# A change to a kernel

A Trainium2 kernel in raw Bass for eight cores. Each change is traced through the code before it is run; then its result is given, and at the end why.

## The inputs

From the reference program:

~~~python
D_MODEL = 2048
BATCH = 4
SEQ = 2048
DEPTH = 2
DEC_BATCH = 128
DEC_SEQ = 8
PAST_LEN = 16384
PAGE_SIZE = 128
D_POOL = D_MODEL // 4
D_SCONV = 3 * D_MODEL // 8
D_CCONV = D_MODEL - D_POOL - D_SCONV
POOL_WINDOWS = (2, 4, 8, 16)
N_POOL_GROUPS = len(POOL_WINDOWS)
POOL_GROUP = D_POOL // N_POOL_GROUPS
POOL_BUF = max(POOL_WINDOWS) - 1
SCONV_K = 3
CCONV_K = 31
FFN_CONV_K = 3
D_FF = 5632
D_IN = D_POOL + 3 * D_SCONV + 2 * D_CCONV
EPS = 1e-6
kernel_name = "hybrid_pool_shortconv_conformer_decoder_step"
def setup_inputs(seed: int = 0) -> dict:
    key = jax.random.key(seed)
    ks = jax.random.split(key, 24)
    f32 = jnp.float32
    nrm = lambda k, shape, s: jax.random.normal(k, shape, f32) * s
    return {
        "x_prompt": nrm(ks[0], (BATCH, SEQ, D_MODEL), 1.0),
        "x_sample": nrm(ks[1], (DEC_BATCH, DEC_SEQ, D_MODEL), 1.0),
        "state_pool": nrm(ks[2], (DEPTH, DEC_BATCH, POOL_BUF, D_POOL), 1.0),
        "state_sconv": nrm(ks[3], (DEPTH, DEC_BATCH, SCONV_K - 1, D_SCONV), 1.0),
        "state_cconv": nrm(ks[4], (DEPTH, DEC_BATCH, CCONV_K - 1, D_CCONV), 0.5),
        "state_ffn": nrm(ks[5], (DEPTH, DEC_BATCH, FFN_CONV_K - 1, 2 * D_FF), 1.0),
        "norm1_g": 1.0 + nrm(ks[6], (DEPTH, D_MODEL), 0.02),
        "w_in": nrm(ks[7], (DEPTH, D_MODEL, D_IN), D_MODEL ** -0.5),
        "pool_w": nrm(ks[8], (DEPTH, N_POOL_GROUPS, POOL_GROUP, POOL_GROUP), POOL_GROUP ** -0.5),
        "pool_scale": 1.0 + nrm(ks[9], (DEPTH, D_POOL), 0.02),
        "sconv_w": nrm(ks[10], (DEPTH, SCONV_K, D_SCONV), SCONV_K ** -0.5),
        "cconv_w": nrm(ks[11], (DEPTH, CCONV_K, D_CCONV), CCONV_K ** -0.5),
        "cconv_b": nrm(ks[12], (DEPTH, D_CCONV), 0.02),
        "cconv_norm_g": 1.0 + nrm(ks[13], (DEPTH, D_CCONV), 0.02),
        "w_out": nrm(ks[14], (DEPTH, D_MODEL, D_MODEL), D_MODEL ** -0.5),
        "norm2_g": 1.0 + nrm(ks[15], (DEPTH, D_MODEL), 0.02),
        "w_up": nrm(ks[16], (DEPTH, D_MODEL, 2 * D_FF), D_MODEL ** -0.5),
        "ffn_conv_w": nrm(ks[17], (DEPTH, FFN_CONV_K, 2 * D_FF), FFN_CONV_K ** -0.5),
        "w_down": nrm(ks[18], (DEPTH, D_FF, D_MODEL), D_FF ** -0.5),
        "final_norm_g": 1.0 + nrm(ks[19], (D_MODEL,), 0.02),
    }
~~~

## The kernel

This version passes the check below. Parts that the changes do not touch are left out, as marked.

~~~python
from contextlib import ExitStack
import numpy as np
import concourse.bass as bass
import concourse.mybir as mybir
from concourse.bass_utils import run_bass_kernel_spmd
F32 = mybir.dt.float32
BF16 = mybir.dt.bfloat16
AF = mybir.ActivationFunctionType
ALU = mybir.AluOpType
MUL, ADD, SUB = ALU.mult, ALU.add, ALU.subtract
AX = mybir.AxisListType
D = 2048
DEPTH = 2
SEQ = 2048
D_POOL, D_SC, D_CC = 512, 768, 768
D_FF = 5632
D_IN = 4352
HC = 586
# ... lines 19 to 23 left out
PLAIN = range(40, 44)
DOWNS = [[(0, 20), (20, 24)], [(0, 20), (20, 20)]]
GROUPS = (0, 1, 2, 3, 4, 10, 5, 6, 7, 8, 9)
WORKED = [*UPS[0], *PLAIN, *UPS[1]]
ENDING = WORKED[-1]
F_ROW, NF_ROW = 40, 4
NP = 1072
NS = 128
T = NP + NS
KEEP = 30
W = T - KEEP
LO_GLU, LO_SHORT, LO_POOL = (0, 30), (27, 30), (15, 30)
LO = 30
# ... lines 37 to 77 left out
        taps = np.zeros((32, D_CC), np.float32)
        taps[:31] = inp["cconv_w"][l]
        taps = taps.reshape(8, 4, 6, 4, 32).transpose(1, 4, 2, 0, 3)
# ... lines 81 to 87 left out
    def hit(self, *key):
        self.n += self.step
        self.seen[key] = self.n
        return self.sem, self.step
    def at(self, *key):
        if self.book is None:
            return self.sem, self.step
        return self.sem, self.book[self.name][key]
    def last(self):
        return self.sem, self.n
def weight_ring(uses):
    place, holder, p = {}, {}, 0
    for key, nk, freed in uses:
# ... lines 101 to 115 left out
def _emit(nc, book):
    def din(name, shape):
        return nc.dram_tensor(name, list(shape), F32, kind="ExternalInput").ap()
    def dout(name, shape):
        return nc.dram_tensor(name, list(shape), F32, kind="ExternalOutput").ap()
# ... lines 121 to 129 stand in the diff
    ident_d = din("ident", [128, 128])
    fng_d = din("fng", [1, D])
    w_in_d = din("w_in", [DEPTH, D, D_IN])
    pool_w_d = din("pool_w", [DEPTH, 4, 128, 128])
    w_out_d = din("w_out", [DEPTH, D, D])
    w_up_d = din("w_up", [DEPTH, D, 2 * D_FF])
# ... lines 136 to 147 stand in the diff
        return es.enter_context(nc.sbuf_tensor("sb_" + name, shape, dt))
    big = sb("big", [128, 7 * 8 * HC], BF16)
    hR = sb("hR", [128, 16 * T], BF16)
    ws = sb("ws", [128, 4, 1024], BF16)
    mixR = sb("mix", [128, 16 * W], BF16)
# ... lines 153 to 160 left out
    identF = sb("identF", [128, 128], F32)
# ... lines 162 to 170 left out
    first2 = cst[:, 96:98]
    EW = 1206
# ... lines 173 to 186 stand in the diff
    s1, u2 = E[2][:, 0:HC], E[2][:, HC:2 * HC]
    bigF = big[:].bitcast(F32)
# ... lines 189 to 192 left out
    ps_all = es.enter_context(nc.psum_tensor("ps", [128, 4096], F32))
# ... lines 194 to 196 left out
    def sig(name, step=1):
        s = Sig(es.enter_context(nc.semaphore(name)), step, name, book)
        seen[name] = s.seen
        return s
    pe_done = sig("tensor_done")
    act_done = sig("scalar_done")
    dve_done = sig("vector_done")
    ident_in = sig("ident_landed", 16)
    mvec_in = [sig(f"mixer_vectors_landed{k}", 16) for k in range(DEPTH)]
    fvec_in = sig("ffn_vectors_landed", 16)
    cst_in = sig("constants_landed", 16)
    x_in = [sig(f"x_landed{k}", 16) for k in range(16)]
# ... lines 209 to 224 stand in the diff
        o = VOFF[name] + c
# ... lines 226 to 263 left out
    NK = NP - LO
    VT_P, VS = 544, 574
    SHIFT_W = 1070
    S_OFF = [NP - lo for lo in LO_SHORT]
    FS_OFF = NK
    P_OFF, PS_OFF = 15, 15 + NK
# ... lines 270 to 272 left out
    LAST = DEPTH - 1
# ... lines 274 to 278 left out
    pool_after = {2: (3,), 3: (2,), 4: (1, 0)}
    pool_before = {3: 3, 4: 2, 5: 0}
# ... lines 281 to 304 left out
    for l in range(DEPTH):
# ... lines 306 to 320 left out
        for part, units in enumerate(UPS):
# ... lines 322 to 326 left out
            for pr in range(8):
                for c in blocks:
                    freed = ("D", l, part, 2 * pr + 1) if c == blocks[-1] else ("chunk", l, part, 2 * pr + 1, c)
# ... lines 330 to 339 left out
        return (3, 2, 1) if (UPS[part][-1] - f) % 2 == 0 else (0, 1, 2)
# ... lines 341 to 366 stand in the diff
                yield slot(12 + j)[32 * s:32 * s + 32, 0:SHIFT_W], vbf(i)[32 * j:32 * j + 32, s:s + SHIFT_W], (l, i, j, s)
    @block.sync
    def _(sp):
        for dc in range(16):
            if dc in (3, 6):
                kind = "G" if dc == 3 else "A"
                sp.wait_ge(*w_in[place[(kind, 0, 0)][0]].at(kind, 0, 0))
# ... lines 374 to 390 stand in the diff
            sp.dma_start(out=uraw_d[l, n], in_=rawb[n % 4]).then_inc(*raw_out[n % 4].hit(l, n))
        def raw_load(l, n, side):
            before = worked_before(PLAIN[n])
            sp.wait_ge(*dve_done.at("c3", "f", l, (before, side), 2, 1))
            sp.wait_ge(*act_done.at("op", l, before, side))
            sp.wait_ge(*raw_out[(2 * n + side) % 4].at(l, 2 * n + side))
            sp.dma_start(out=E[side][:, 0:W], in_=uraw_d[l, 2 * n + side]).then_inc(*raw_in[side].hit(l, PLAIN[n]))
        def x_load(phase, dc):
            if phase == ("O", 0):
                src = xin_d[dc, :, LO:T]
            else:
                src = xres_d[dc]
# ... lines 403 to 407 left out
        def x_stream(phase, norm):
            for dc in range(16):
# ... lines 410 to 413 left out
                elif 0 < dc < 13:
                    sp.wait_ge(*x_out[dc - 1].last())
                    if norm is not None:
                        sp.wait_ge(*act_done.at("h", norm, dc - 1))
                    x_load(phase, dc + 3)
                if phase[2:] == (0,) and dc in (2, 6, 10):
# ... lines 420 to 447 stand in the diff
            for dc in (9, 10):
                x_load(("O", l), dc)
            if l < LAST:
                sp.wait_ge(*dve_done.at("ev", "O", l, 0))
# ... lines 452 to 479 left out
            else:
                states_out(10)
                sp.wait_ge(*pe_done.at("P4", l, ENDING))
                for dc in range(4):
                    x_load(("D", l, 1), dc)
                sp.wait_ge(*dve_done.at("slot", l, ENDING))
# ... lines 486 to 498 stand in the diff
        for n, (key, src, nk, _freed) in enumerate(loads):
            kind, l, i = key[:3]
# ... lines 501 to 504 left out
            half, before = place[key]
            for ended in before:
                pool.wait_ge(*pe_done.at(*ended))
            dst = wide(half, nk) if kind in "OD" else wr[:, half * 8:half * 8 + nk, :]
# ... lines 509 to 519 left out
    def _(pe):
        held = [None] * 8
# ... lines 522 to 533 left out
        def bank(user, freed):
            k = turn["bank"] % 2
            turn["bank"] += 1
            claim([6 + k], freed)
            bank_of[user] = pC[:, k * 512:k * 512 + 512]
            return bank_of[user]
# ... lines 540 to 548 left out
        def proj(key, lo, gates=None, middle=None):
            half, _ = place[key]
            pe.wait_ge(*w_in[half].at(*key))
            ps = tile(key, (act_done, ("raw",) + key[1:]) if key[0] == "U" else (dve_done, ("ev",) + key))
            blocks = cols_at(T - lo) if key[0] == "A" else thirds(T - lo)
            src = hB if key[0] == "U" else hA[:, :, lo:T]
            for k in range(16):
                if gates is not None:
                    pe.wait_ge(*act_done.at(*gates, k))
                if k == 8 and middle is not None:
                    middle()
                for p0, c0, n in blocks:
                    ins = pe.matmul(ps[:, p0:p0 + n], lhsT=wr[:, half * 8 + k, :], rhs=src[:, k, c0:c0 + n], start=(k == 0), stop=(k == 15))
            ins.then_inc(*pe_done.hit(*key))
        def first_projections():
# ... lines 564 to 566 left out
                tiles.append((place[key][0], tile(key, (dve_done, ("ev",) + key)), thirds(T) if kind == "G" else cols_at(T)))
            for k in range(16):
                pe.wait_ge(*(dve_done if k % 2 else act_done).at("h", 0, k))
                for kind, (half, ps, blocks) in zip("GA", tiles):
                    if k == 0:
                        pe.wait_ge(*w_in[half].at(kind, 0, 0))
                    for p0, c0, n in blocks:
                        ins = pe.matmul(ps[:, p0:p0 + n], lhsT=wr[:, half * 8 + k, :], rhs=hA[:, k, c0:c0 + n], start=(k == 0), stop=(k == 15))
                    if k == 15:
                        ins.then_inc(*pe_done.hit(kind, 0, 0))
        def norm_sums(norm, after, lo):
# ... lines 578 to 583 left out
            tile_of[key] = []
            c0 = 0
            for dst, m in ((b0, 512), (b1, 512), (spare[0], 512 - width), (spare[1], T - lo - 1536 + width)):
                ins = pe.matmul(dst[:, 0:m], lhsT=onesB[:], rhs=fin_n[:, c0:c0 + m], start=True, stop=True)
# ... lines 588 to 605 stand in the diff
                pe.wait_ge(*s.at(l, i))
# ... lines 607 to 609 left out
            for q in range(8):
                for p0, c0, n in blocks:
                    for j in range(4):
                        u = u0 + 4 * q + c0
# ... lines 614 to 625 stand in the diff
            for p0, c0, n in thirds(W):
                ins = pe.matmul(ps[:, p0:p0 + n], lhsT=poolw[:, g, :], rhs=slot(kslot[g])[:, c0:c0 + n], start=True, stop=True)
            ins.then_inc(*pe_done.hit("Q", l, g))
        def product(name, l, f, ps, lhsT, rhs, start):
            for k in range(8):
                for p0, c0 in ((0, 0), (512, HC // 2)):
                    ins = pe.matmul(ps[:, p0:p0 + HC // 2], lhsT=lhsT[:, k, :], rhs=rhs[:, k, c0:c0 + HC // 2],
# ... lines 633 to 666 left out
        def down(l, part, dc, steps, ps=None):
# ... lines 668 to 670 left out
                ps = side_tile(key, dc % 2, (dve_done, ("ev",) + key))
            order = [c + k for c in down_blocks(l, part) for k in range(4)]
            for n in steps:
# ... lines 674 to 680 left out
                for p0, c0, m in thirds(W):
                    ins = pe.matmul(ps[:, p0:p0 + m], lhsT=w, rhs=act_slot(f0 + k)[:, c0:c0 + m],
# ... lines 683 to 685 left out
                elif dc % 2 and k % 4 == 3:
                    ins.then_inc(*pe_done.hit("chunk", l, part, dc, k - 3))
            return ps
        pe.wait_ge(*dve_done.at("ones"))
        for l in range(DEPTH):
            for i in range(6):
# ... lines 692 to 710 stand in the diff
                pe.wait_ge(*dve_done.at("csum", l, 5))
                for p0, c0, n in thirds(W):
                    ins = pe.matmul(ps[:, p0:p0 + n], lhsT=onesB[:], rhs=slot(15)[:, c0:c0 + n], start=True, stop=True)
# ... lines 714 to 725 stand in the diff
                    proj(("B", l, i), LO, middle=lambda: conv31(l, 5))
                elif i in pool_before:
# ... lines 728 to 739 stand in the diff
                key = ("O", l, dc)
# ... lines 741 to 743 left out
                ps = tile(key, (dve_done, ("ev",) + key))
                for j, k in enumerate(out_order):
                    w = wide(place[("O", l, dc // 2, k // 4)][0])[:, k % 4, dc % 2 * 128:dc % 2 * 128 + 128]
                    if dc == 0 and k in mix_gate:
                        s, ev = mix_gate[k]
                        pe.wait_ge(*s.at(*ev))
                    for p0, c0, n in thirds(W):
                        ins = pe.matmul(ps[:, p0:p0 + n], lhsT=w, rhs=slot(kslot[k])[:, c0:c0 + n],
# ... lines 752 to 759 left out
            for part, units in enumerate(UPS):
# ... lines 761 to 773 left out
                down(l, part, 0, (nf - 1,), ps0)
# ... lines 775 to 780 stand in the diff
            for kc in range(16):
                if ti == 0 and kc == 15:
                    pe.wait_ge(*dve_done.at("ev", "D", LAST, 1, 15))
                pe.matmul(ps[0:n, kc * 128:kc * 128 + 128], lhsT=x_tile(("D", LAST, 1), kc)[:, c0:c0 + n], rhs=identF[:], is_transpose=True,
                          start=(kc % 4 == 0), stop=False)
            for k in range(NF_ROW):
                if ti == 0:
                    pe.wait_ge(*wrow_in.at(k))
                    pe.wait_ge(*dve_done.at("slot", LAST, F_ROW + k))
                for db in range(4):
                    ins = pe.matmul(ps[0:n, db * 512:db * 512 + 512], lhsT=act_slot(F_ROW + k)[:, c0:c0 + n], rhs=wrow[:, k, db * 512:db * 512 + 512],
                                    start=False, stop=(k == NF_ROW - 1))
# ... lines 793 to 799 stand in the diff
                act.wait_ge(*dve_done.at("n", norm, c - 2))
            act.activation(out=(total if c == 0 else E[c % 2])[:, 0:n], in_=x[:, 0:n], func=AF.Square).then_inc(*act_done.hit("nsq", norm, c))
            if norm or c % 2 == 0:
                act.activation(out=h, in_=x[:, 0:n], func=AF.Copy, scale=V(gname, c)).then_inc(*act_done.hit("h", norm, c))
        def inverse_root(key, pieces, out, inv_n):
            act.wait_ge(*pe_done.at(*key))
            for src, dst in pieces:
                act.activation(out=dst, in_=src, func=AF.Ln, bias=epsT[:], scale=inv_n).then_inc(*act_done.hit(*key))
            act.wait_ge(*act_done.last())
# ... lines 809 to 841 stand in the diff
            if i > 3:
                act.wait_ge(*dve_done.at("taps", l, i - 1))
            ps = tile_of[("K", l, i)]
# ... lines 845 to 858 left out
        def pool_out(l, g):
            act.wait_ge(*pe_done.at("Q", l, g))
            act.activation(out=by3(slot(kslot[g])), in_=spread(tile_of[("Q", l, g)], W), func=AF.Copy, scale=V("psc", g)).then_inc(*act_done.hit("Q", l, g))
        def first_tap(l, i, kind, dst, ext, s_off, ready, wname, ci):
            act.wait_ge(*dve_done.at(*ready))
# ... lines 864 to 870 stand in the diff
        def first_sums(l, part, f):
# ... lines 872 to 889 left out
        def old_state(l, f, side):
# ... lines 891 to 893 left out
            before = worked_before(f)
            if before is not None:
                act.wait_ge(*dve_done.at("c3", "f", l, (before, side), 2, 1))
# ... lines 897 to 904 stand in the diff
            if before is not None:
                act.wait_ge(*dve_done.at("slot", l, before))
# ... lines 907 to 925 left out
        for l in range(DEPTH):
# ... lines 927 to 944 stand in the diff
                    act.wait_ge(*pe_done.at("K", l, i - 1))
                for dst, src, key in shifts(1, l, i):
                    act.dma_start(out=dst, in_=src).then_inc(*shifted[1].hit(*(key[:2] if key[2:] == (3, 3) else key)))
# ... lines 948 to 961 stand in the diff
                    pool_out(l, pool_before[i])
                if i == 0:
# ... lines 964 to 980 stand in the diff
                    act.wait_ge(*x_out[dc].at("D", l - 1, 1))
            for dc in range(16):
                act.wait_ge(*dve_done.at("ev", "O", l, dc))
# ... lines 984 to 1028 left out
        for ti, (_c, n, _d, _r) in enumerate(rows_y):
# ... lines 1030 to 1041 left out
    def _(v):
# ... lines 1043 to 1060 left out
            v.tensor_tensor(out=by3(x), in0=spread(tile_of[key], W), in1=by3(x), op=ADD).then_inc(*dve_done.hit("ev", *key))
# ... lines 1062 to 1137 left out
        for l in range(DEPTH):
# ... lines 1139 to 1144 left out
            def taps(i, part):
                room, parts = tap_room(i)
                t0, t1 = parts[part]
                n = t1 - t0
# ... lines 1149 to 1155 stand in the diff
                v.tensor_tensor(out=prod, in0=windows(E[i % 2], VS + t0 * 16, n), in1=tap_weights(i, t0, n), op=MUL).then_inc(*dve_done.hit())
                v.wait_ge(*dve_done.last())
                if part == 0:
                    v.tensor_reduce(out=dst, in_=prod.rearrange("p t n -> p n t"), op=ADD, axis=AX.X).then_inc(*dve_done.hit())
# ... lines 1160 to 1167 left out
            def conv_sum(i):
                v.wait_ge(*act_done.at("csq", l, i))
                v.wait_ge(*dve_done.last())
                v.tensor_tensor(out=slot(15) if i == 5 else tb1, in0=tb1, in1=E[2][:, 0:W], op=ADD).then_inc(*dve_done.hit("csum", l, i))
            def norm_in(i):
                if i == 0:
                    v.wait_ge(*act_done.at("R", "csum", l))
                v.scalar_tensor_tensor(out=ccf(i), in0=ccf(i), scalar=V("cg", i), in1=tb1, op0=MUL, op1=MUL).then_inc(*dve_done.hit("cn", l, i))
# ... lines 1176 to 1188 stand in the diff
                    m = 368 - (2 * sh - 1) * 16
                    v.wait_ge(*dve_done.last())
                    v.tensor_tensor(out=nxt[:, sh:PS_OFF], in0=cur[:, sh:PS_OFF], in1=cur[:, 0:PS_OFF - sh], op=ADD).then_inc(*dve_done.hit())
                    v.tensor_tensor(out=nxt[:, PS_OFF:PS_OFF + m], in0=cur[:, PS_OFF:PS_OFF + m],
                                    in1=cur[:, PS_OFF + sh * 16:PS_OFF + sh * 16 + m], op=ADD).then_inc(*dve_done.hit())
# ... lines 1194 to 1200 left out
                v.tensor_tensor(out=d[:, FIRST - LO:FIRST - LO + 16], in0=f16b, in1=E0[:, p0:p0 + 16], op=SUB).then_inc(*dve_done.hit("pd", l, g))
# ... lines 1202 to 1208 left out
            for i in range(6):
# ... lines 1210 to 1213 left out
                if i > 0:
                    parts = len(tap_room(i - 1)[1])
                    tap_matrices(i - 1)
                    for part in range(parts // 2):
                        taps(i - 1, part)
                v.wait_ge(*act_done.at("sg", l, i))
                v.tensor_tensor(out=tb0[:, 0:n], in0=tb0[:, 0:n], in1=R0[:, lg:T], op=MUL).then_inc(*dve_done.hit())
# ... lines 1221 to 1227 stand in the diff
                t0 = NP - 30 - lg
                v.tensor_tensor(out=Eb[:, VT_P:VT_P + n - t0], in0=ps[:, t0:n], in1=tb0[:, t0:n], op=MUL).then_inc(*dve_done.hit("ev", "A", l, i))
                if i > 0:
                    for part in range(parts // 2, parts):
# ... lines 1232 to 1234 left out
            for i in range(6):
# ... lines 1236 to 1240 left out
                v.wait_ge(*dve_done.last())
                v.tensor_tensor(out=tb0[:, 0:n], in0=tb0[:, 0:n], in1=R0[:, ls:T], op=MUL).then_inc(*dve_done.hit())
                if i == 0:
                    tap_matrices(5)
                    conv_sum(4)
# ... lines 1246 to 1258 stand in the diff
                conv3(tb0, "s", l, i, Eb, S_OFF[l], "sw", i)
                v.tensor_tensor(out=tb0[:, 0:W], in0=tb0[:, 0:W], in1=R0[:, LO:T], op=MUL).then_inc(*dve_done.hit())
                if i == 0:
                    taps(5, 0)
# ... lines 1263 to 1267 left out
                v.tensor_tensor(out=by3(slot(kslot[4 + i])), in0=spread(tile_of[("B", l, i)], W), in1=by3(tb0[:, 0:W]), op=MUL).then_inc(*dve_done.hit("ev", "B", l, i))
                if i == 0:
                    taps(5, 2)
                    taps(5, 3)
                if i == 2:
# ... lines 1273 to 1286 stand in the diff
            v.wait_ge(*act_done.at("R", "S", 2 * l + 1))
# ... lines 1288 to 1317 left out
                        v.tensor_tensor(out=E[side][:, 0:W], in0=E[side][:, 0:W], in1=R0[:, LO:T], op=MUL).then_inc(*dve_done.hit("ev", "U", l, f, side))
# ... lines 1319 to 1322 left out
        for ti, (_c, n, _d, _r) in enumerate(rows_y):
# ... lines 1324 to 1326 left out
    es.close()
# ... lines 1328 to 1333 stand in the diff
    return a.reshape(11, 128, 2, 4, 34).transpose(4, 2, 0, 3, 1).reshape(34, 2 * D_FF)
def _unjmajor(a, R):
    return np.ascontiguousarray(np.transpose(a.reshape(R, 16, a.shape[-1])[::-1], (1, 0, 2)))
def kernel(**inp):
    inp = {k: np.asarray(v) for k, v in inp.items()}
# ... lines 1339 to 1342 left out
    ident = np.eye(128, dtype=np.float32)
    in_maps = []
    for c in range(NCORES):
        b, half = c // 2, c % 2
        sl = slice(16 * c, 16 * c + 16)
# ... lines 1348 to 1357 left out
        cst[:, 64:96] = np.tile(np.eye(32, dtype=np.float32), (4, 1))
# ... lines 1359 to 1367 stand in the diff
            "fng": np.asarray(inp["final_norm_g"], np.float32).reshape(1, D),
            "ident": ident,
            "w_in": inp["w_in"],
            "pool_w": inp["pool_w"],
# ... lines 1372 to 1377 left out
    R = res.results
    B = 4
    y_prompt = np.zeros((B, SEQ, D), np.float32)
    y_sample = np.zeros((128, 8, D), np.float32)
    new_pool_p = np.zeros((DEPTH, B, 15, D_POOL), np.float32)
    new_sconv_p = np.zeros((DEPTH, B, 2, D_SC), np.float32)
    new_cconv_p = np.zeros((DEPTH, B, 30, D_CC), np.float32)
    new_ffn_p = np.zeros((DEPTH, B, 2, 2 * D_FF), np.float32)
    new_pool_s = np.zeros((DEPTH, 128, 15, D_POOL), np.float32)
    new_sconv_s = np.zeros((DEPTH, 128, 2, D_SC), np.float32)
    new_cconv_s = np.zeros((DEPTH, 128, 30, D_CC), np.float32)
    new_ffn_s = np.zeros((DEPTH, 128, 2, 2 * D_FF), np.float32)
    for c in range(NCORES):
        b, half = c // 2, c % 2
        r = R[c]
        sl = slice(16 * c, 16 * c + 16)
        if half == 0:
            y_prompt[b, 0:NY] = r["yp"]
# ... lines 1396 to 1410 stand in the diff
~~~

## The check

Each version is built for the chip and then run in the instruction-level simulator with its race detector on. The run must end, and the outputs must be finite and agree with the reference within bounds. A version can fail by a data race, a semaphore race, a deadlock, NaN or inf, wrong values, a read of memory that it has not written, or a refusal by the build. The simulator fills memory that was never written with NaN and refuses most reads of bytes that still belong to an earlier tile. The race detector takes semaphore waits and drains, with what follows from them, as order. Queue order serves between TensorE's matmuls and transposes, except in the row-tile case below; on another engine it does not order a compute instruction's write after an earlier compute instruction's read, whatever the distance. It also counts as data races, when nothing orders them, two engines on one PSUM bank and 32-partition quadrant, reads included; two matmuls from different row tiles of one tiling mode into one bank and quadrant; and two Pool instructions in which different Q7 cores both read or both write the same 16 partitions, the cores being counted from each operand's start partition. A wait on an engine's compute instruction covers its earlier compute instructions. Most reads of SBUF or PSUM bytes last written under another tensor's name are refused, padding included.

## Change 1, to the kernel above

~~~diff
--- before.py
+++ after.py
@@ -121,9 +121,9 @@
     xin_d = din("xT", [16, 128, T])
     xres_d = nc.dram_tensor("xres", [16, 128, W], F32, kind="Internal").ap()
     uraw_d = nc.dram_tensor("uraw", [DEPTH, 8, 128, W], F32, kind="Internal").ap()
-    stp_d = din("st_pool", [DEPTH, 240, D_POOL])
-    sts_d = din("st_sconv", [DEPTH, 32, D_SC])
-    stc_d = din("st_cconv", [DEPTH, 480, D_CC])
+    stp_d = din("st_pool", [DEPTH, 4, 128, 240])
+    sts_d = din("st_sconv", [DEPTH, 6, 128, 32])
+    stc_d = din("st_cconv", [DEPTH, 6, 128, 480])
     stf_d = din("st_ffn", [DEPTH, 11, 128, 256])
     vecs_d = din("vecs", [DEPTH, 128, NV])
     cst_d = din("cst", [128, 98])
@@ -136,12 +136,9 @@
     w_down_d = din("w_down", [DEPTH, D_FF, D])
     yp_d = dout("yp", [NY, D])
     ys_d = dout("ys", [NS, D])
-    o_pool_p = dout("o_pool_p", [DEPTH, 15, D_POOL])
-    o_sconv_p = dout("o_sconv_p", [DEPTH, 2, D_SC])
-    o_cconv_p = dout("o_cconv_p", [DEPTH, 30, D_CC])
-    o_pool_s = dout("o_pool_s", [DEPTH, 240, D_POOL])
-    o_sconv_s = dout("o_sconv_s", [DEPTH, 32, D_SC])
-    o_cconv_s = dout("o_cconv_s", [DEPTH, 480, D_CC])
+    o_pool = dout("o_pool", [DEPTH, 4, 128, 255])
+    o_sconv = dout("o_sconv", [DEPTH, 6, 128, 34])
+    o_cconv = dout("o_cconv", [DEPTH, 6, 128, 510])
     o_ffn = dout("o_ffn", [DEPTH, 11, 128, 8 * 34])
     es = ExitStack()
     def sb(name, shape, dt):
@@ -173,14 +170,12 @@
     PW = 1425
     TB0, TB1 = 3 * EW, 3 * EW + T
     OX = TB1 + W
-    ar = sb("ar", [128, OX + 1024], F32)
+    ar = sb("ar", [128, OX + 784], F32)
     E = [ar[:, k * EW:(k + 1) * EW] for k in range(3)]
     tb0 = ar[:, TB0:TB0 + T]
     tb1 = ar[:, TB1:TB1 + W]
     PB = [ar[:, k * PW:(k + 1) * PW] for k in range(3)]
     f16b = ar[:, 3 * PW:3 * PW + 16]
-    stg = [ar[:, OX + 128 * k:OX + 128 * k + 128] for k in range(4)]
-    tailb = [ar[:, OX + 512 + 128 * k:OX + 640 + 128 * k] for k in range(2)]
     stX = [ar[:, OX + 256 * k:OX + 256 * k + 256].rearrange("p (a b) -> p a b", b=32) for k in range(2)]
     oS = ar[:, OX + 512:OX + 784].rearrange("p (a b) -> p a b", b=34)
     fin_n = E[2].bitcast(BF16)
@@ -209,16 +204,19 @@
     x_out = [sig(f"x_stored{k}", 16) for k in range(16)]
     w_in = [sig(f"weights_landed{k}", 16) for k in range(NHALF)]
     pw_in = sig("pool_weights_landed", 16)
-    st_in = [sig(f"state_landed{k}", 16) for k in range(4)]
+    cs_in = [sig(f"conv_state_landed{k}", 16) for k in range(2)]
+    ss_in = [sig(f"short_state_landed{k}", 16) for k in range(2)]
+    ps_in = sig("pool_state_landed", 16)
     fst_in = [sig(f"ffn_state_landed{k}", 16) for k in range(2)]
     raw_out = [sig(f"plain_chunk_stored{k}", 16) for k in range(4)]
     raw_in = [sig(f"plain_chunk_landed{k}", 16) for k in range(2)]
     shifted = [sig(f"shifted_copies_landed{k}", 16) for k in range(2)]
     wrow_in = sig("row_weights_landed", 16)
     fng_in = sig("final_gain_landed", 16)
-    tail_out = [sig(f"tail_stored{k}", 16) for k in range(2)]
+    cs_out = [sig(f"conv_state_stored{k}", 16) for k in range(2)]
+    ss_out = [sig(f"short_state_stored{k}", 16) for k in range(2)]
+    ps_out = sig("pool_state_stored", 16)
     fs_out = sig("ffn_state_stored", 16)
-    shift_out = sig("old_states_stored", 16)
     y_out = [sig(f"y_stored{k}", 16) for k in range(3)]
     block = es.enter_context(nc.Block())
     def V(name, c=0, n=1):
@@ -341,26 +339,7 @@
     def worked_before(f):
         n = WORKED.index(f)
         return WORKED[n - 1] if n else None
-    def state_rows(n):
-        return [(r, min(120, n - r)) for r in range(0, n, 120)]
-    def state_source(key):
-        kind, l, i = key
-        src, n = {"cs": (stc_d, 480), "ss": (sts_d, 32), "ps": (stp_d, 240)}[kind]
-        return n, src[l, :, i * 128:(i + 1) * 128]
-    stage_of, held, n_st = {}, [None] * 4, 0
-    for l in range(DEPTH):
-        order = [("cs", l, i) for i in range(6)]
-        for i in range(6):
-            order.append(("ss", l, i))
-            order += [("ps", l, g) for g in pool_after.get(i, ())]
-        for key in order:
-            at = []
-            for _r in state_rows(state_source(key)[0]):
-                at.append((n_st % 4, held[n_st % 4]))
-                held[n_st % 4] = key
-                n_st += 1
-            stage_of[key] = at
-    tile_of, bank_of, tails_end = {}, {}, {}
+    tile_of, bank_of = {}, {}
     def shifts(q, l, i):
         for j in (2 * q, 2 * q + 1):
             for s in range(4):
@@ -374,17 +353,35 @@
             if dc == 15:
                 sp.wait_ge(*act_done.at("h", 0, 0))
             sp.dma_start(out=x_start(dc), in_=xin_d[dc]).then_inc(*x_in[dc].hit("start"))
-        def state(key):
-            rows, src = state_source(key)
-            for (k, before), (r0, n) in zip(stage_of[key], state_rows(rows)):
-                if before is not None:
-                    sp.wait_ge(*pe_done.at(*before))
-                    if before[1] < key[1]:
-                        sp.wait_ge(*act_done.at("fst", before[1], ENDING, 1))
-                sp.dma_start(out=stg[k][0:n, :], in_=src[r0:r0 + n, :]).then_inc(*st_in[k].hit(*key, r0))
+        def conv_state(l, i):
+            if i < 2:
+                sp.wait_ge(*dve_done.at("E", l))
+            else:
+                sp.wait_ge(*dve_done.at("taps", l, i - 2))
+                sp.wait_ge(*cs_out[i % 2].at(l, i - 2))
+            sp.dma_start(out=E[i % 2][:, VS + NS:VS + NS + 480], in_=stc_d[l, i]).then_inc(*cs_in[i % 2].hit(l, i))
+        def short_state(l, i):
+            if i < 2:
+                sp.wait_ge(*dve_done.at("taps", l, 4 + i))
+                sp.wait_ge(*cs_out[i].at(l, 4 + i))
+            elif i == 2:
+                sp.wait_ge(*dve_done.at("c3", "s", l, 0, 2, 1))
+            else:
+                sp.wait_ge(*dve_done.at("pd", l, pool_before[i]))
+                sp.wait_ge(*ps_out.at(l, pool_before[i]))
+            sp.dma_start(out=E[i % 2][:, S_OFF[l] + NS:S_OFF[l] + NS + 32], in_=sts_d[l, i]).then_inc(*ss_in[i % 2].hit(l, i))
+        def pool_state(l, i, g):
+            if g == 0:
+                sp.wait_ge(*dve_done.at("pd", l, 1))
+                sp.wait_ge(*ps_out.at(l, 1))
+            else:
+                sp.wait_ge(*dve_done.at("pz", l, i))
+            sp.dma_start(out=PB[0][:, PS_OFF + NS:PS_OFF + NS + 240], in_=stp_d[l, g]).then_inc(*ps_in.hit(l, g))
         def ffn_states(l, n):
             if n >= 2:
                 sp.wait_ge(*act_done.at("fst", l, 4 * GROUPS[n - 2] + 3, 1))
+            elif l > 0:
+                sp.wait_ge(*act_done.at("fst", l - 1, 4 * GROUPS[10 - n] + 3, 1))
             sp.dma_start(out=stX[n % 2], in_=stf_d[l, GROUPS[n]].rearrange("p (a b) -> p a b", b=32)).then_inc(*fst_in[n % 2].hit(l, GROUPS[n]))
         def raw_store(l, n):
             sp.wait_ge(*act_done.at("raw", l, PLAIN[n // 2], n % 2))
@@ -420,28 +417,28 @@
                     for side in range(2):
                         raw_load(phase[1], dc // 4 + 1, side)
         for l in range(DEPTH):
-            state(("cs", l, 0))
+            conv_state(l, 0)
+            conv_state(l, 1)
             if l > 0:
                 sp.wait_ge(*dve_done.at("slot", l - 1, ENDING))
             sp.dma_start(out=vecs[:, NVM:NV], in_=vecs_d[l, :, NVM:NV]).then_inc(*fvec_in.hit(l))
             for i in range(6):
-                state(("cs", l, i + 1) if i < 5 else ("ss", l, 0))
                 sp.wait_ge(*dve_done.at("v", l, i))
                 if i > 0:
                     sp.wait_ge(*pe_done.at("K", l, i - 1))
                 for dst, src, key in shifts(0, l, i):
                     sp.dma_start(out=dst, in_=src).then_inc(*shifted[0].hit(*(key[:2] if key[2:] == (1, 3) else key)))
+                if 0 < i < 5:
+                    conv_state(l, i + 1)
             for i in range(6):
-                if i > 0:
-                    state(("ss", l, i))
-                for g in pool_after.get(i, ()):
-                    state(("ps", l, g))
+                short_state(l, i)
                 if i == 0 and l > 0:
                     for dc in range(12, 16):
                         sp.wait_ge(*x_out[dc].last())
                 for dc in range(2 * i, min(2 * i + 2, 9)):
                     x_load(("O", l), dc)
-            sp.wait_ge(*pe_done.at("ss", l, 5))
+                for g in pool_after.get(i, ()):
+                    pool_state(l, i, g)
             ffn_states(l, 0)
             ffn_states(l, 1)
             sp.wait_ge(*pe_done.at("B", l, 5))
@@ -486,13 +483,15 @@
                 for dc in range(4, 16):
                     sp.wait_ge(*dve_done.at("ev", "D", l, 1, dc - 4))
                     x_load(("D", l, 1), dc)
-            sp.dma_start(out=o_pool_s[l, 8 * 16:15 * 16, :], in_=stp_d[l, 0:7 * 16, :]).then_inc(*shift_out.hit("p", l))
-            sp.dma_start(out=o_cconv_s[l, 8 * 16:30 * 16, :], in_=stc_d[l, 0:22 * 16, :]).then_inc(*shift_out.hit("c", l))
         sp.dma_start(out=gfin, in_=fng_d.broadcast_to([128, D])).then_inc(*fng_in.hit("fng"))
         for ti, (_c, n, dst, r0) in enumerate(rows_y):
             sp.wait_ge(*dve_done.at("y", ti))
             sp.dma_start(out=dst[r0:r0 + n, :], in_=ybuf[ti % 3][0:n, :]).then_inc(*y_out[ti % 3].hit(ti))
-        for s in (*tail_out, fs_out, shift_out, *y_out):
+        for k in range(2):
+            sp.wait_ge(*cs_out[k].at(LAST, 4 + k))
+            sp.wait_ge(*ss_out[k].at(LAST, 4 + k))
+        sp.wait_ge(*ps_out.at(LAST, 0))
+        for s in (fs_out, *y_out):
             sp.wait_ge(*s.last())
     @block.gpsimd
     def _(pool):
@@ -588,18 +587,6 @@
                 tile_of[key].append((dst[:, 0:m], c0, m))
                 c0 += m
             ins.then_inc(*pe_done.hit(*key))
-        def state_T(key):
-            rows, _ = state_source(key)
-            ps = bank(key, (act_done, key))
-            for (k, _), (r0, n) in zip(stage_of[key], state_rows(rows)):
-                pe.wait_ge(*st_in[k].at(*key, r0))
-                ins = pe.transpose(out=ps[:, r0:r0 + n], in_=stg[k][0:n, :], identity=identF[0:n, 0:n])
-            ins.then_inc(*pe_done.hit(*key))
-        def tails(key, parts):
-            pe.wait_ge(*dve_done.at(*key))
-            for w, src, n in parts:
-                ps = bank(("tail", w) + key, (act_done, ("tail", w) + key))
-                pe.transpose(out=ps[0:n, 0:128], in_=src, identity=identF[:]).then_inc(*pe_done.hit("tail", w, *key))
         def conv31(l, i):
             ps = (between if i == 5 else tile)(("K", l, i), (act_done, ("K", l, i)))
             for s in shifted:
@@ -614,12 +601,6 @@
                         ins = pe.matmul(ps[32 * j:32 * j + 32, p0:p0 + n], lhsT=tapm[:, 4 * q + j, :], rhs=slot(12 + j)[:, u:u + n],
                                         start=(q == 0), stop=(q == 7))
             ins.then_inc(*pe_done.hit("K", l, i))
-        def glu_tails(l, i):
-            tails(("ev", "A", l, i), [(0, E[i % 2][:, VT_P:VT_P + 30], 30), (1, E[i % 2][:, VS:VS + 128], 128)])
-        def sconv_tails(l, i):
-            tails(("ev", "H", l, i), [(0, E[i % 2][:, S_OFF[l] - 2:S_OFF[l] + 32], 34)])
-        def pool_tails(l, g):
-            tails(("ev", "P", l, g), [(0, PB[0][:, PS_OFF - 15:PS_OFF], 15), (1, PB[0][:, PS_OFF:PS_OFF + 128], 128)])
         def pool_product(l, g):
             pe.wait_ge(*dve_done.at("pd", l, g))
             ps = between(("Q", l, g), (act_done, ("Q", l, g)))
@@ -692,19 +673,12 @@
                 if i == 0 and l == 0:
                     first_projections()
                     norm_sums(0, ("G", 0, 0), 0)
-                    pe.wait_ge(*ident_in.at("ident"))
-                    state_T(("cs", l, i))
                     continue
                 proj(("G", l, i), LO_GLU[l], ("h", 2 * l) if i == 0 else None)
                 if i == 0:
                     norm_sums(2 * l, ("G", l, 0), LO_GLU[l])
+                proj(("A", l, i), LO_GLU[l])
                 if i > 0:
-                    state_T(("cs", l, i))
-                proj(("A", l, i), LO_GLU[l])
-                if i == 0:
-                    state_T(("cs", l, i))
-                else:
-                    glu_tails(l, i - 1)
                     conv31(l, i - 1)
             def norm_sum():
                 ps = between(("csum", l), (act_done, ("csum", l)))
@@ -714,12 +688,7 @@
                 ins.then_inc(*pe_done.hit("csum", l))
             for i in range(6):
                 proj(("C", l, i), LO_SHORT[l], middle=norm_sum if i == 2 else None)
-                if i == 0:
-                    glu_tails(l, 5)
-                if i in pool_before:
-                    pool_tails(l, pool_before[i])
                 proj(("H", l, i), LO_SHORT[l], middle=(lambda: pool_product(l, 1)) if i == 5 else None)
-                state_T(("ss", l, i))
                 if i == 3:
                     pe.wait_ge(*pw_in.at(l))
                 if i == 0:
@@ -728,12 +697,8 @@
                     proj(("B", l, i), LO, middle=lambda: pool_product(l, pool_before[i]))
                 else:
                     proj(("B", l, i), LO)
-                sconv_tails(l, i)
                 for g in pool_after.get(i, ()):
                     proj(("P", l, g), LO_POOL[l])
-                    state_T(("ps", l, g))
-                    if g == 0:
-                        pool_tails(l, 1)
             mix_gate = {15: (act_done, ("cn", l, 5)), 0: (act_done, ("Q", l, 0)), 9: (dve_done, ("ev", "B", l, 5))}
             mix_gate[10] = (act_done, ("cn", l, 5))
             for dc in range(16):
@@ -775,6 +740,7 @@
                 down(l, part, 1, (nf - 1,), ps1)
                 for dc in range(2, 16):
                     down(l, part, dc, range(nf))
+        pe.wait_ge(*ident_in.at("ident"))
         for ti, (c0, n, _d, _r) in enumerate(rows_y):
             ps = pRow[ti % 2]
             claim(range(4 * (ti % 2), 4 * (ti % 2) + 4), (dve_done, ("y", ti)))
@@ -793,7 +759,6 @@
             ins.then_inc(*pe_done.hit("row", ti))
     @block.scalar
     def _(act):
-        tail_n = [0]
         def x_done(norm, c, gname, x, h, total):
             n = W if norm else T
             if c > 2:
@@ -809,33 +774,17 @@
             act.activation(out=out, in_=out, func=AF.Exp, scale=-0.5).then_inc(*act_done.hit("R", *key))
         def norm_root(norm, lo):
             inverse_root(("S", norm), [(src, R0[:, lo + c0:lo + c0 + n]) for src, c0, n in tile_of[("S", norm)]], R0[:, lo:T], 1.0 / D)
-        def state_copy(key, dst, freed):
-            act.wait_ge(*pe_done.at(*key))
-            act.wait_ge(*dve_done.at(*freed))
-            act.activation(out=dst, in_=bank_of[key][:, 0:state_source(key)[0]], func=AF.Copy).then_inc(*act_done.hit(*key))
-        def cs_copy(l, i):
-            state_copy(("cs", l, i), E[i % 2][:, VS + NS:VS + NS + 480], ("taps", l, i - 2) if i > 1 else ("E", l))
-        def tails(key, parts):
-            for w, n, dst in parts:
-                b = tail_n[0] % 2
-                tail_n[0] += 1
-                act.wait_ge(*pe_done.at("tail", w, *key))
-                if tail_out[b].n:
-                    act.wait_ge(*tail_out[b].last())
-                act.activation(out=tailb[b][0:n, :], in_=bank_of[("tail", w) + key][0:n, 0:128], func=AF.Copy).then_inc(*act_done.hit("tail", w, *key))
-                act.wait_ge(*act_done.last())
-                r = 0
-                for d in dst:
-                    act.dma_start(out=d, in_=tailb[b][r:r + d.shape[0], :]).then_inc(*tail_out[b].hit(w, r, *key))
-                    r += d.shape[0]
-        def glu_tails(l, i):
-            tails(("ev", "A", l, i), [(0, 30, [o_cconv_p[l, :, i * 128:(i + 1) * 128]]),
-                                      (1, 128, [o_cconv_s[l, 0:8 * 16, i * 128:(i + 1) * 128]])])
-        def sconv_tails(l, i):
-            tails(("ev", "H", l, i), [(0, 34, [o_sconv_p[l, :, i * 128:(i + 1) * 128], o_sconv_s[l, :, i * 128:(i + 1) * 128]])])
-        def pool_tails(l, g):
-            tails(("ev", "P", l, g), [(0, 15, [o_pool_p[l, :, g * 128:(g + 1) * 128]]),
-                                      (1, 128, [o_pool_s[l, 0:8 * 16, g * 128:(g + 1) * 128]])])
+        def conv_state_out(l, i):
+            act.wait_ge(*cs_in[i % 2].at(l, i))
+            act.wait_ge(*dve_done.at("ev", "A", l, i))
+            act.dma_start(out=o_cconv[l, i], in_=E[i % 2][:, VT_P:VS + 480]).then_inc(*cs_out[i % 2].hit(l, i))
+        def short_state_out(l, i):
+            act.wait_ge(*dve_done.at("ev", "H", l, i))
+            act.dma_start(out=o_sconv[l, i], in_=E[i % 2][:, S_OFF[l] - 2:S_OFF[l] + 32]).then_inc(*ss_out[i % 2].hit(l, i))
+        def pool_state_out(l, g):
+            act.wait_ge(*ps_in.at(l, g))
+            act.wait_ge(*dve_done.at("ev", "P", l, g))
+            act.dma_start(out=o_pool[l, g], in_=PB[0][:, PS_OFF - 15:PS_OFF + 240]).then_inc(*ps_out.hit(l, g))
         def conv_out(l, i):
             act.wait_ge(*pe_done.at("K", l, i))
             c = LO - KEEP
@@ -864,7 +813,7 @@
             lo, e0 = conv_start(kind, l)
             act.activation(out=dst[:, lo:NK], in_=ext[:, e0:e0 + NK - lo], func=AF.Copy, scale=V((wname, 0), ci)).then_inc(*act_done.hit("t0", kind, l, i, 0))
             if kind == "s":
-                act.wait_ge(*act_done.at("ss", l, i))
+                act.wait_ge(*ss_in[i % 2].at(l, i))
             act.activation(out=dst[:, NK:W], in_=ext[:, s_off + 32:s_off + 32 + NS], func=AF.Copy, scale=V((wname, 0), ci)).then_inc(*act_done.hit("t0", kind, l, i, 1))
         def quarter(name, l, f, ps, dst):
             act.activation(out=by2(dst), in_=two(ps), func=AF.Copy).then_inc(*act_done.hit(name, l, f))
@@ -897,8 +846,10 @@
             act.activation(out=E[side][:, FS_OFF + NS:FS_OFF + NS + 32], in_=stX[n % 2][:, ch, :], func=AF.Copy).then_inc(*act_done.hit("fst", l, f, side))
         def new_state(l, f, side):
             if f % 4 == 0 and side == 0:
-                for t in (tails_end[l] if f == 0 else [fs_out.at(l, GROUPS[GROUPS.index(f // 4) - 1])]):
-                    act.wait_ge(*t)
+                if f:
+                    act.wait_ge(*fs_out.at(l, GROUPS[GROUPS.index(f // 4) - 1]))
+                elif l > 0:
+                    act.wait_ge(*fs_out.at(l - 1, GROUPS[-1]))
             act.activation(out=oS[:, side * 4 + f % 4, :], in_=E[side][:, FS_OFF - 2:FS_OFF + 32], func=AF.Copy).then_inc(*act_done.hit("op", l, f, side))
         def ffn_tap(l, f, side):
             before = worked_before(f)
@@ -927,18 +878,12 @@
             for i in range(6):
                 if i == 0:
                     norm_root(2 * l, LO_GLU[l])
-                if i > 0:
-                    cs_copy(l, i)
                 act.wait_ge(*dve_done.at("ev", "G", l, i))
                 act.activation(out=tb0[:, 0:T - LO_GLU[l]], in_=tb0[:, 0:T - LO_GLU[l]], func=AF.Sigmoid).then_inc(*act_done.hit("sg", l, i))
-                if i == 0:
-                    cs_copy(l, i)
-                if i == 1 and l > 0:
-                    act.wait_ge(*fs_out.at(l - 1, GROUPS[-1]))
                 if i > 1:
                     conv_square(l, i - 2)
                 if i > 0:
-                    glu_tails(l, i - 1)
+                    conv_state_out(l, i - 1)
                     conv_out(l, i - 1)
                 act.wait_ge(*dve_done.at("v", l, i))
                 if i > 0:
@@ -948,14 +893,11 @@
             for i in range(6):
                 if i == 0:
                     conv_square(l, 4)
-                    glu_tails(l, 5)
-                if i in pool_before:
-                    pool_tails(l, pool_before[i])
+                    conv_state_out(l, 5)
                 if i == 5:
                     pool_out(l, 1)
-                state_copy(("ss", l, i), E[i % 2][:, S_OFF[l] + NS:S_OFF[l] + NS + 32],
-                           ("taps", l, 4) if i == 0 else ("taps", l, 5) if i == 1 else ("c3", "s", l, 0, 2, 1) if i == 2 else ("pd", l, pool_before[i]))
                 first_tap(l, i, "s", tb0, E[i % 2], S_OFF[l], ("ev", "H", l, i), "sw", i)
+                short_state_out(l, i)
                 if i == 0:
                     conv_out(l, 5)
                 if i in pool_before:
@@ -964,17 +906,16 @@
                     conv_square(l, 5)
                 if i == 1:
                     act.wait_ge(*dve_done.at("csum", l, 5))
-                sconv_tails(l, i)
                 if i == 1:
                     inverse_root(("csum", l), [(spread(tile_of[("csum", l)], W), by3(tb1))], tb1, 1.0 / D_CC)
                 if i == 2:
                     for c in range(6):
                         norm_out(l, c)
                 for g in pool_after.get(i, ()):
-                    state_copy(("ps", l, g), PB[0][:, PS_OFF + NS:PS_OFF + NS + 240], ("pz", l, i) if g else ("pd", l, 1))
-                    if g == 0:
-                        pool_tails(l, 1)
-            tails_end[l] = [t.last() for t in tail_out]
+                    pool_state_out(l, g)
+            for k in range(2):
+                act.wait_ge(*ss_out[k].at(l, 4 + k))
+            act.wait_ge(*ps_out.at(l, 0))
             act.wait_ge(*fvec_in.at(l))
             if l > 0:
                 for dc in range(12, 16):
@@ -1149,7 +1090,7 @@
                 prod = room[:, 0:n * NS].rearrange("p (t n) -> p t n", t=n)
                 dst = ccf(i)[:, NP - KEEP:W]
                 if part == 0:
-                    v.wait_ge(*act_done.at("cs", l, i))
+                    v.wait_ge(*cs_in[i % 2].at(l, i))
                     if i == 5:
                         v.wait_ge(*pe_done.at("K", l, 5))
                 v.wait_ge(*dve_done.last())
@@ -1176,13 +1117,13 @@
             def pool_mix(g):
                 v.wait_ge(*pe_done.at("P", l, g))
                 if g == 0:
-                    v.wait_ge(*pe_done.at("tail", 1, "ev", "P", l, 1))
+                    v.wait_ge(*ps_out.at(l, 1))
                 v.wait_ge(*dve_done.last())
                 E0, E1, E2 = PB
                 n = T - lp
                 first = P_OFF + W - n
                 v.tensor_tensor(out=by3(E0[:, first:first + n]), in0=spread(tile_of[("P", l, g)], n), in1=by3(R0[:, lp:T]), op=MUL).then_inc(*dve_done.hit("ev", "P", l, g))
-                v.wait_ge(*act_done.at("ps", l, g))
+                v.wait_ge(*ps_in.at(l, g))
                 cur, sh, step = E0, 1, 0
                 while sh < KWIN[g]:
                     nxt = (E1, E2)[step % 2]
@@ -1221,7 +1162,7 @@
                 v.wait_ge(*dve_done.last())
                 v.wait_ge(*pe_done.at("A", l, i))
                 if i > 1:
-                    v.wait_ge(*pe_done.at("tail", 1, "ev", "A", l, i - 2))
+                    v.wait_ge(*cs_out[i % 2].at(l, i - 2))
                 ps = tile_of[("A", l, i)]
                 Eb = E[i % 2]
                 v.tensor_tensor(out=vbf(i)[:, lg:NP], in0=ps[:, 0:NP - lg], in1=tb0[:, 0:NP - lg], op=MUL).then_inc(*dve_done.hit("v", l, i))
@@ -1246,13 +1187,13 @@
                 v.wait_ge(*dve_done.last())
                 v.wait_ge(*pe_done.at("H", l, i))
                 if i == 0:
-                    v.wait_ge(*pe_done.at("tail", 1, "ev", "A", l, 4))
+                    v.wait_ge(*cs_out[0].at(l, 4))
                     v.wait_ge(*pe_done.at("K", l, 4))
                 if i == 1:
-                    v.wait_ge(*pe_done.at("tail", 1, "ev", "A", l, 5))
+                    v.wait_ge(*cs_out[1].at(l, 5))
                     v.wait_ge(*pe_done.at("K", l, 5))
                 if i > 1:
-                    v.wait_ge(*pe_done.at("tail", 0, "ev", "H", l, i - 2))
+                    v.wait_ge(*ss_out[i % 2].at(l, i - 2))
                 v.tensor_tensor(out=by3(Eb[:, 0:n]), in0=spread(tile_of[("H", l, i)], n), in1=by3(tb0[:, 0:n]), op=MUL).then_inc(*dve_done.hit("ev", "H", l, i))
                 if i == 1:
                     conv_sum(5)
@@ -1273,14 +1214,14 @@
                     for k in range(6):
                         norm_in(k)
                 if i in pool_after:
-                    v.wait_ge(*pe_done.at("tail", 0, "ev", "H", l, i))
+                    v.wait_ge(*ss_out[i % 2].at(l, i))
                     v.wait_ge(*dve_done.last())
                     for k in range(3):
                         v.memset(PB[k][:, 0:16], 0.0).then_inc(*dve_done.hit("pz", l, i))
                     for g in pool_after[i]:
                         pool_mix(g)
                     g = pool_after[i][-1]
-                    v.wait_ge(*pe_done.at("tail", 1, "ev", "P", l, g))
+                    v.wait_ge(*ps_out.at(l, g))
             for dc in range(16):
                 x_add(("O", l), dc, 2 * l + 1)
             v.wait_ge(*fvec_in.at(l))
@@ -1328,6 +1269,10 @@
     return seen
 def _jmajor(a):
     return np.ascontiguousarray(np.transpose(a[:, ::-1], (1, 0, 2))).reshape(a.shape[1] * a.shape[0], a.shape[2])
+def _columns(a):
+    return np.ascontiguousarray(a.T).reshape(a.shape[1] // 128, 128, a.shape[0])
+def _rows(a):
+    return a.reshape(a.shape[0] * 128, a.shape[2]).T
 def _by_feature(a):
     return np.ascontiguousarray(a.reshape(32, 2, 11, 4, 128).transpose(2, 4, 1, 3, 0)).reshape(11, 128, 256)
 def _by_row(a):
@@ -1359,9 +1304,9 @@
         cst[:, 96:98] = float(half)
         m = {
             "xT": np.ascontiguousarray(x.T).reshape(16, 128, T),
-            "st_pool": np.stack([_jmajor(inp["state_pool"][l, sl]) for l in range(DEPTH)]),
-            "st_sconv": np.stack([_jmajor(inp["state_sconv"][l, sl]) for l in range(DEPTH)]),
-            "st_cconv": np.stack([_jmajor(inp["state_cconv"][l, sl]) for l in range(DEPTH)]),
+            "st_pool": np.stack([_columns(_jmajor(inp["state_pool"][l, sl])) for l in range(DEPTH)]),
+            "st_sconv": np.stack([_columns(_jmajor(inp["state_sconv"][l, sl])) for l in range(DEPTH)]),
+            "st_cconv": np.stack([_columns(_jmajor(inp["state_cconv"][l, sl])) for l in range(DEPTH)]),
             "st_ffn": np.stack([_by_feature(_jmajor(inp["state_ffn"][l, sl])) for l in range(DEPTH)]),
             "vecs": vecs,
             "cst": cst,
@@ -1396,15 +1341,15 @@
         else:
             y_prompt[b, NY:SEQ] = r["yp"][2 * NY - SEQ:]
             for l in range(DEPTH):
-                new_pool_p[l, b] = r["o_pool_p"][l]
-                new_sconv_p[l, b] = r["o_sconv_p"][l]
-                new_cconv_p[l, b] = r["o_cconv_p"][l]
+                new_pool_p[l, b] = _rows(r["o_pool"][l])[0:15]
+                new_sconv_p[l, b] = _rows(r["o_sconv"][l])[0:2]
+                new_cconv_p[l, b] = _rows(r["o_cconv"][l])[0:30]
                 new_ffn_p[l, b] = _by_row(r["o_ffn"][l])[0:2]
         y_sample[sl] = _unjmajor(r["ys"], 8)
         for l in range(DEPTH):
-            new_pool_s[l, sl] = _unjmajor(r["o_pool_s"][l], 15)
-            new_sconv_s[l, sl] = _unjmajor(r["o_sconv_s"][l], 2)
-            new_cconv_s[l, sl] = _unjmajor(r["o_cconv_s"][l], 30)
+            new_pool_s[l, sl] = _unjmajor(_rows(r["o_pool"][l])[15:], 15)
+            new_sconv_s[l, sl] = _unjmajor(_rows(r["o_sconv"][l])[2:], 2)
+            new_cconv_s[l, sl] = _unjmajor(_rows(r["o_cconv"][l])[30:], 30)
             new_ffn_s[l, sl] = _unjmajor(_by_row(r["o_ffn"][l])[2:], 2)
     return (y_prompt, y_sample, new_pool_p, new_sconv_p, new_cconv_p, new_ffn_p,
             new_pool_s, new_sconv_s, new_cconv_s, new_ffn_s)
~~~

### Trace

**Step 1. The hunks, in the diff's order.**
- DRAM: `stp_d`, `sts_d` and `stc_d` become feature-major. Six outputs become `o_pool` (255 columns), `o_sconv` (34) and `o_cconv` (510).
- SBUF: `ar` shrinks to `OX + 784`, and `stg` and `tailb` go.
- Semaphores: `st_in`, `tail_out` and `shift_out` go. `cs_in`, `ss_in`, `ps_in`, `cs_out`, `ss_out` and `ps_out` come in.
- Sync: staging loads become `conv_state`, `short_state` and `pool_state`, straight into `E` and `PB[0]`. `ffn_states` gains a wait. The old-state DRAM copies go, and the final waits change.
- Tensor: `state_T` and all tails go. The identity wait moves before the row loop.
- Scalar: PSUM copies and tails become DMAs `conv_state_out`, `short_state_out` and `pool_state_out`. The oS guard changes.
- - Vector: waits on transposes become waits on `cs_out`, `ss_out` and `ps_out`, and waits on Scalar's copies become waits on `cs_in` and `ps_in`.
- Host: `_columns` and `_rows` are added.

**Step 2. Do the slices fit and carry the right columns?** EW = 1206 and VS = 574, so the convolution state fills E columns 702:1182. `VT_P:VS+480` is 544:1054, which is 510 columns: 30 prompt ones, then 480 state ones. `_jmajor` puts the newest first, so VS:VS+480 is 128 new plus 352 old columns, as the removed copies gave.

S_OFF = [1045, 1042]. The state ends at 1205 at most, and the output is 34 columns. PS_OFF = 1057, so PB[0] ends at 1057+128+240 = 1425 = PW, and the output is 15+240 = 255. stX ends at OX+512 and oS at OX+784, the new size. `_rows` turns [6,128,510] into [510,768]. Shapes and values agree.

**Step 3. Can the convolution states deadlock or overwrite?** Sync issues (l,0) and (l,1) after `dve_done.at("E", l)`; the line that makes that event is left out. At i = 1 it issues (l,2) after `taps(l,0)` and `cs_out[0].at(l,0)`. Vector finishes taps 0 in its iteration 1, and Scalar issues that store in its iteration 1 after `cs_in` and `ev A`.

At i = 4 sync issues (l,5), needing taps 3 and store 3, both from iteration 4. No wait needs something that sync has yet to issue. `ev A` writes 544:702, apart from the load at 702:1182. Before the next `ev A` in the same buffer, Vector waits `cs_out[i % 2].at(l, i - 2)`. The sequence holds.

**Step 4. Are the short-state loads safe?**
- i = 0 and 1 wait for taps 4 or 5 and for their stores.
- i = 2 waits `c3 s l 0 2 1`, the last tap of unit 0, which follows Scalar's first tap. The store of unit 0 reads S_OFF-2:S_OFF+32 and the load starts at S_OFF+128, so they are disjoint.
- i = 3, 4 and 5 wait `pd` and `ps_out` of groups 3, 2 and 0.

Taps 5 needs K(l,5), whose shifts were issued in the first loop. No cycle shows.

**Step 5. Does each overwriting of E by the pool buffers wait for the new short-state stores?** PB lies over E in `ar`: PB[0] is 0:1425, PB[1] is 1425:2850 and PB[2] is 2850:4275, while E[0] is 0:1206 and E[1] is 1206:2412.

The stores are `act.dma_start(out=o_sconv[l, i], in_=E[i % 2][:, S_OFF[l] - 2:S_OFF[l] + 32])`. For l = 0, i = 1 this reads E[1] columns 1043:1077, which is ar 2249:2283, inside PB[1].

After i = 2, `pool_after[2]` is (3,). Vector runs `v.wait_ge(*ss_out[i % 2].at(l, i))` with i = 2, which is `ss_out[0]`, the store of unit 2. The store of unit 1 counts on `ss_out[1]`.

**Step 6. What does Vector then write?** The memset takes PB[1][0:16], ar 1425:1441, which misses the range. In `pool_mix(3)`, the first pass has cur = PB[0], sh = 1 and nxt = PB[1]. `v.tensor_tensor(out=nxt[:, sh:PS_OFF], ...)` writes PB[1][1:1057], ar 1426:2482. That covers all of 2249:2283. The loop runs at least once, since the smallest window is 2.

**Step 7. Does anything else order that write after the store of unit 1?** The printed waits on `ss_out` are these:
- Vector at H(l,i) for i > 1. H(l,2) waits unit 0. H(l,3) waits unit 1, but it comes after the pool mix of i = 2 in Vector's program.
- Vector before pools at i = 2, 3 and 4, for units 2, 3 and 4.
- Scalar after its whole loop, for units 4 and 5.
- Sync at the end.

None reaches unit 1 before `pool_mix(3)`. `ps_in.at(l, 3)` comes from a load that waited only `pz`. `pe_done.at("P", l, 3)` brings no store. Since the `ss_out` names are new, a wait on them in untouched left-out lines would not exist.

**Step 8. Could unit 2's completion imply unit 1's?** Both stores are issued by Scalar, unit 1 first. The Trainium skill's page "DMA: Bandwidth & Descriptors" says completion is not FIFO per issuing engine, and that the ordering an author has is the completion semaphore. It does say that a later descriptor finishing means an earlier one on the same ring has finished reading, and both stores use 128 partitions. That is a property of one ring and not a wait. The check counts semaphore waits and drains, with what follows from them, and says queue order does not order a compute instruction's write after an earlier compute instruction's read outside TensorE.

The removed wait, on the transpose of unit 2, covered unit 1's because Tensor is one engine. The replacement, on separate DMAs, does not. The store's read and Vector's write are unordered.

**Step 9. Remaining places.**
- Pool at i = 3 waits unit 3, and unit 2 was waited at i = 2. Pool at i = 4 waits unit 4, and unit 3 was waited earlier. Only unit 1 is missed, in each layer.
- `pool_state(l, 4, 0)` waits `pd` and `ps_out` of group 1. `pool_mix(0)` also waits `ps_out.at(l, 1)` before rewriting PB[0].
- The semaphores are met in turn. `ss_out[1]` rises for unit 3 only after `ev H 3`, behind Vector's wait for unit 1; `ps_in` rises only after the earlier waiters have passed.
- `ffn_states` at l = 1: n = 0 waits GROUPS[10], n = 1 waits GROUPS[9], matching parity.
- oS at f = 0 of layer 1 waits layer 0's last store.
- The identity is used now only in the row loop, after its wait.

**Step 10. Weighing.** Layouts, space and progress hold in the printed lines. The one fault is the unordered pair in layer 0: the store of short state 1 reading ar 2249:2283, and group 3's first pool addition writing it. In practice the store has probably drained by then, so values would be right, but the detector goes by order. The forecast is a data race. The remaining doubt is whether the detector grants order between DMAs of one queue.

Verdict before the run: it fails with a data race (chance of passing: 10 in 100).

### Result

The version passed the check. It also gave the right result on a Trainium2 chip.

## Why change 1 passed

A near version failed with a data race:

~~~text
RaceCondition: Single-core race (core 0)
WRITE(sb_ar) without proper synchronization with prior op READ(sb_ar) that updates short_state_stored1 to 48, but this WRITE only waited on short_state_stored1 >= 32. The prior op is SDMA packets on HWDGE queue of Activation (qActDynamicHW) engines 0,1,2,3,4,5,6,7,8,9,10,11,12,13,14,15 (#66 on engine 0).
Prior Instruction I-24579 : ACT DMACopy out=[dt.float32@o_sconv_set+21760:[[34, 128], [1, 34]]] in=[dt.float32@sb_ar_set+2249:[[6772, 128], [1, 34]]] queue=qActDynamicHW mode=Copy oob_is_err=True cce_op=AluOpType.bypass single_packet=False ant_dge_precooked=True  update:S[short_state_stored1]+=16
[cut]
~~~

From that version to this one:

~~~diff
--- before.py
+++ after.py
@@ -488,5 +488,9 @@
             sp.wait_ge(*dve_done.at("y", ti))
             sp.dma_start(out=dst[r0:r0 + n, :], in_=ybuf[ti % 3][0:n, :]).then_inc(*y_out[ti % 3].hit(ti))
-        for s in (*cs_out, *ss_out, ps_out, fs_out, *y_out):
+        for k in range(2):
+            sp.wait_ge(*cs_out[k].at(LAST, 4 + k))
+            sp.wait_ge(*ss_out[k].at(LAST, 4 + k))
+        sp.wait_ge(*ps_out.at(LAST, 0))
+        for s in (fs_out, *y_out):
             sp.wait_ge(*s.last())
     @block.gpsimd
@@ -910,4 +914,7 @@
                 for g in pool_after.get(i, ()):
                     pool_state_out(l, g)
+            for k in range(2):
+                act.wait_ge(*ss_out[k].at(l, 4 + k))
+            act.wait_ge(*ps_out.at(l, 0))
             act.wait_ge(*fvec_in.at(l))
             if l > 0:
~~~

The easiest place to break is the last short-state store of a layer. It reads `E[i % 2][:, S_OFF[l] - 2:S_OFF[l] + 32]` while the next phase reuses `E`. Vector waits on `ss_out` inside the short loop only for units 0 to 4, and for unit 5 it has no wait.

The line that keeps this right is Scalar's `act.wait_ge(*ss_out[k].at(l, 4 + k))` after that loop. With k = 1 it waits for unit 5.

The near version lacked it, and its message names that store. Its destination offset is 21760 = 5 × 128 × 34, which is layer 0, unit 5, and the source offset is 2249 = 1206 + 1043. Units 1, 3 and 5 raise `short_state_stored1` to 16, 32 and 48. The write had waited only for 32, that is unit 3.

The writer is not printed. It is likely Scalar's Square into `E[c % 2]` at c = 1, whose 1170 columns cover the range.

The pool additions over unit 1's store are safe for another reason. Vector waits for unit 2's store, issued later on the same Activation queue. Both move 128 partitions, so each uses all 16 engines, and the Trainium skill's DMA page says a descriptor's completion means earlier ones on that engine and queue have finished reading.

The trace in hindsight. Step 8 went wrong with "That is a property of one ring and not a wait." The wait is `v.wait_ge(*ss_out[i % 2].at(l, i))` at i = 2. Its full count needs unit 2's share on every one of the 16 rings, and unit 1's store lies earlier on each of them. The step quoted the needed reading rule from the DMA page and then set it aside. It took "completion is not FIFO per issuing engine" as deciding, but the page's example is a later k = 1 DMA after an earlier k = 16 one; here the printed 128 partitions give 16 for both. The rule about a write after an earlier read on an engine's queue does not cancel a semaphore wait.

Step 9's "Only unit 1 is missed" is therefore false. So are Step 7's "None reaches unit 1 before `pool_mix(3)`" and Step 10's "The one fault is the unordered pair in layer 0", since Vector's wait for unit 2 reaches unit 1's read. Step 7 listed Scalar's waits for units 4 and 5 without asking what they protect: unit 5 has no Vector wait, since `pool_after` has no entry 5.

To carry over. When per-tile DMA stores on the Activation queue replace on-engine readers, check that each store's source is covered before a compute instruction overwrites it by a full-count wait, either its own or that of a later DMA on the same queue using the same engines, and look first at the last store before the buffer changes purpose.
